# A change to a kernel

A Trainium2 kernel in Tile for eight cores. Each change is traced through the code before it is run; then its result is given, and at the end why.

## The inputs

From the reference program:

~~~python
D_MODEL = 1024
BATCH = 1
SEQ = 512
DEPTH = 1
D_FF = 2816
MLSTM_HEADS = 4
MLSTM_DQK = 128
MLSTM_DV = 256
MLSTM_CHUNK = 64
CONV_WIDTH = 4
FOX_HEADS = 16
FOX_DH = 64
FOX_BLOCK = 128
N_MOD = 9
EPS = 1e-6
MLSTM_QK = MLSTM_HEADS * MLSTM_DQK
MLSTM_V = MLSTM_HEADS * MLSTM_DV
FOX_W = FOX_HEADS * FOX_DH
MIX_SPLITS = (MLSTM_QK, MLSTM_QK, MLSTM_V, MLSTM_V, MLSTM_HEADS, MLSTM_HEADS, FOX_W, FOX_W, FOX_W, FOX_HEADS, D_MODEL, D_MODEL)
MIX_WIDTH = 2 * MLSTM_QK + 2 * MLSTM_V + 2 * MLSTM_HEADS + 3 * FOX_W + FOX_HEADS + 2 * D_MODEL
kernel_name = "hybrid_mlstm_fox_macaron_adaln"
_drawn_inputs = setup_float32
def setup_float32(seed: int = 0) -> dict:
    key = jax.random.key(0)
    ks = jax.random.split(key, 24)
    f32 = jnp.float32
    L = DEPTH
    D = D_MODEL
    def nrm(k, shape, scale):
        return jax.random.normal(k, shape, f32) * scale
    def gain(k, shape):
        return 1.0 + 0.05 * jax.random.normal(k, shape, f32)
    offs = _mix_offsets()
    b_mix = nrm(ks[9], (L, MIX_WIDTH), 0.02)
    b_mix = b_mix.at[:, offs[5]:offs[6]].add(jnp.linspace(3.0, 6.0, MLSTM_HEADS))
    b_mix = b_mix.at[:, offs[9]:offs[10]].add(jnp.linspace(2.0, 7.0, FOX_HEADS))
    return {
        "x": nrm(ks[0], (BATCH, SEQ, D), 1.0),
        "c": nrm(ks[1], (BATCH, D), 1.0),
        "w_ada": nrm(ks[2], (L, D, N_MOD * D), 0.5 * D ** -0.5),
        "b_ada": nrm(ks[3], (L, N_MOD * D), 0.02),
        "ffn1_norm_g": gain(ks[4], (L, D)),
        "ffn1_w_in": nrm(ks[5], (L, D, 2 * D_FF), D ** -0.5),
        "ffn1_w_out": nrm(ks[6], (L, D_FF, D), D_FF ** -0.5),
        "mix_norm_g": gain(ks[7], (L, D)),
        "w_mix": nrm(ks[8], (L, D, MIX_WIDTH), D ** -0.5),
        "b_mix": b_mix,
        "conv_w": nrm(ks[10], (L, CONV_WIDTH, 2 * MLSTM_QK), CONV_WIDTH ** -0.5),
        "conv_b": nrm(ks[11], (L, 2 * MLSTM_QK), 0.02),
        "mlstm_norm_g": gain(ks[12], (L, MLSTM_HEADS, MLSTM_DV)),
        "fox_q_norm_g": gain(ks[13], (L, FOX_HEADS, FOX_DH)),
        "fox_k_norm_g": gain(ks[14], (L, FOX_HEADS, FOX_DH)),
        "w_branch_a": nrm(ks[15], (L, MLSTM_V, D), MLSTM_V ** -0.5),
        "w_branch_b": nrm(ks[16], (L, FOX_W, D), FOX_W ** -0.5),
        "w_out": nrm(ks[17], (L, D, D), D ** -0.5),
        "ffn2_norm_g": gain(ks[18], (L, D)),
        "ffn2_w_in": nrm(ks[19], (L, D, 2 * D_FF), D ** -0.5),
        "ffn2_w_out": nrm(ks[20], (L, D_FF, D), D_FF ** -0.5),
    }
def setup_float32(seed=0):
    import zlib
    import numpy as np
    out = dict(_drawn_inputs(seed))
    spreads = {}
    factors = {'b_ada': 3.69,
     'ffn1_norm_g': 7.629,
     'mix_norm_g': 8.0,
     'conv_b': 64.0,
     'mlstm_norm_g': 44.7,
     'fox_q_norm_g': 8.0,
     'fox_k_norm_g': 8.0,
     'ffn2_norm_g': 7.689,
     'conv_w': 3.448}
    for name, (base, spread) in spreads.items():
        noise = np.random.default_rng([zlib.crc32(name.encode()), seed]).standard_normal(out[name].shape)
        drawn = base * np.exp(spread * noise) if base else spread * noise
        out[name] = __import__('jax').numpy.asarray(drawn.astype(out[name].dtype))
    for name, factor in factors.items():
        out[name] = (out[name] * factor).astype(out[name].dtype)
    return out
def setup_inputs():
    return {k: jnp.asarray(v).astype(jnp.bfloat16) for k, v in setup_float32(0).items()}
~~~

## The kernel

This version passes the check below. Parts that the changes do not touch are left out, as marked.

~~~python
import math
import concourse.bass as bass
from concourse import mybir
from concourse.masks import make_identity
BF = mybir.dt.bfloat16
HF = mybir.dt.float16
F32 = mybir.dt.float32
U32 = mybir.dt.uint32
I32 = mybir.dt.int32
AF = mybir.ActivationFunctionType
OP = mybir.AluOpType
AX = mybir.AxisListType
GROUPS = [list(range(8))]
CORES = ("core_a", "core_b", "hbm")
EPS = 1e-6
NEG = -1e30
BULK = 4
HT = 256
CH = ((0, 128), (128, 128), (256, 96))
def input_shard_spec():
    return {
        "ffn1_w_out": (None, CORES, None),
        "ffn2_w_out": (None, None, CORES),
        "w_out": (None, None, CORES),
    }
def kernel(tc, ins, outs):
    nc = tc.nc
    out = outs[0]
    pe, ve, sc, gp, sp = nc.tensor, nc.vector, nc.scalar, nc.gpsimd, nc.sync
    with (
        tc.sbuf_pool(name="wts", bufs=1) as wp,
        tc.sbuf_pool(name="keep", bufs=1) as kp,
        tc.sbuf_pool(name="tmp", bufs=2) as tp,
        tc.sbuf_pool(name="rows", bufs=1) as t1,
        tc.tile_pool(name="dram", bufs=1, space=bass.MemoryType.DRAM) as dp,
        tc.psum_pool(name="pmm", bufs=3) as pm,
        tc.psum_pool(name="psc", bufs=2) as pc,
        tc.psum_pool(name="pav", bufs=2) as pv,
        tc.psum_pool(name="psm", bufs=1) as pq,
    ):
        PE_ONLY = {mybir.EngineType.PE}
        ALL3 = {mybir.EngineType.PE, mybir.EngineType.DVE, mybir.EngineType.Activation}
        def small(shape, dt, name):
            t = pq.tile([128, 160], F32, name=name, tag="sm")
            if dt != F32:
                t = t[:].bitcast(dt)
            n = 1
            for i in shape[1:]:
                n *= i
            t = t[0:shape[0], 0:n]
            return t if len(shape) == 2 else t.rearrange("p (a b) -> p a b", a=shape[1])
        def mmt(name="mm"):
            return pm.tile([128, 512], F32, name=name, tag="mm")
        def exchange(dst, src, stream, a2a=False, pat=None):
            with tc.collective(replica_groups=GROUPS, shared_outs=[dst], sems=1, stream=stream) as cc:
                pat = {"rearrange": "R p S f -> S p R f"} if a2a else pat or {"repeat": "R p f -> S p R f"}
                inc = cc.remote_dma_broadcast_einops(dst, src, remote_sem=cc.sems[0], **pat)
                cc.wait_inc(cc.sems[0], inc, acquire=[dst])
        SYNC = mybir.DependencyInfo(mybir.DependencyClass.Sync, mybir.DependencyReason.DATA)
        big = []
        def bulk(dst, src, after=None):
            ins_ = sp.dma_start(out=dst, in_=src)
            if len(big) >= BULK:
                tc.add_manual_dep(ins_.ins, big[-BULK].ins.name, SYNC, reason="bulk loads in flight")
            if after is not None:
                tc.add_manual_dep(ins_.ins, after.ins.name, SYNC, reason="late loads")
            big.append(ins_)
            return ins_
        ones = kp.tile([128, 256], BF, name="ones")
        ve.memset(ones[:], 1.0)
        pid = sp.partition_id()
        onez = kp.tile([128, 16], F32, name="onez")
        ve.memset(onez[:], 0.0)
        ve.memset(onez[:, 8:9], 1.0)
        oneh = kp.tile([128, 8], F32, name="oneh")
        vc = kp.tile([8, 128], BF, name="vc")
        v1 = kp.tile([128, 128], BF, name="v1")
        v2 = kp.tile([128, 128], BF, name="v2")
        xt = [kp.tile([128, 1024], BF, name=f"xt{t}") for t in range(4)]
        sc.dma_start(out=vc[:], in_=ins["c"][0].rearrange("(k p) -> k p", p=128))
        for t in range(2):
            sc.dma_start(out=xt[t][:], in_=ins["x"][0, t * 128:(t + 1) * 128, :])
        ident = kp.tile([128, 128], BF, name="ident")
        make_identity(nc, ident[:])
        gp.dma_start(out=v1[0:72, :], in_=ins["b_ada"][0].rearrange("(k p) -> k p", p=128))
        for i, n in enumerate(("ffn1_norm_g", "mix_norm_g", "ffn2_norm_g")):
            gp.dma_start(out=v1[72 + 8 * i:80 + 8 * i, :], in_=ins[n][0].rearrange("(k p) -> k p", p=128))
        hid = nc.s_assert_within(pid >> 1, 0, 3, skip_runtime_bounds_check_because="core index is below 8")
        wada = ins["w_ada"][0].rearrange("(k p) c -> p k c", p=128)
        def load_ada(name, first, per, after=None):
            t = wp.tile([128, 8, per * 128], BF, name=name, tag=name if per == 2 else "wa")
            src = wada[:, :, bass.ds(pid * (per * 128) + first * 128, per * 128)]
            for k in range(0, 8, 4):
                bulk(t[:, k:k + 4, :], src[:, k:k + 4, :], after)
            return t
        def load_w_in(n, between=()):
            t = wp.tile([128, 8, 2, 352], BF, name="wi_" + n)
            src = ins[n][0].rearrange("(k p) c -> p k c", p=128)
            for j in range(2):
                for x_ in between if j else ():
                    bulk(*x_)
                for k in range(0, 8, 4):
                    bulk(t[:, k:k + 4, j, :], src[:, k:k + 4, bass.ds(pid * 352 + 2816 * j, 352)])
            return t
        def load_w_out(n):
            t = wp.tile([128, 3, 1024], BF, name="wo_" + n)
            for ci, (c0, m) in enumerate(CH):
                bulk(t[:m, ci, :], ins[n][0, c0:c0 + m, :])
            return t
        wa1 = load_ada("wa1", 0, 2)
        wi1 = load_w_in("ffn1_w_in", [(xt[t][:], ins["x"][0, t * 128:(t + 1) * 128, :]) for t in range(2, 4)])
        wo1 = load_w_out("ffn1_w_out")
        xo = kp.tile([128, 4, 128], BF, name="xo")
        sp.dma_start(out=xo[:], in_=ins["x"][0].rearrange("(t p) f -> p t f", p=128)[:, :, bass.ds(pid * 128, 128)])
        sp.dma_start(out=oneh[:], in_=onez[:, bass.ds(8 - pid, 8)])
        wa2 = load_ada("wa2", 16, 3)
        wmix = ins["w_mix"][0].rearrange("(k p) c -> p k c", p=128)
        bmix = ins["b_mix"]
        wT = wp.tile([128, 8, 4, 128], BF, name="wT")
        wK = wp.tile([128, 8, 768], BF, name="wK")
        graw = wp.tile([128, 9, 4], BF, name="graw")
        bK = wp.tile([128, 768], BF, name="bK")
        ve.memset(bK[:], 0.0)
        cbw = kp.tile([128, 2, 128], BF, name="cbw")
        ve.memset(cbw[:], 0.0)
        col_qm, col_km = hid * 128, hid * 128 + 512
        col_v0 = pid * 128 + 1024
        col_v1 = nc.s_assert_within((pid - (pid & 1) * 2) * 128 + 1152, 1024, 1920,
                                    skip_runtime_bounds_check_because="the other block of this pair")
        col_o, col_vf = pid * 128 + 2048, pid * 128 + 5128
        col_qf, col_kf = pid * 128 + 3080, pid * 128 + 4104
        col_ga, col_gb = pid * 128 + 6168, pid * 128 + 7192
        col_i, col_f, col_ff = hid + 3072, hid + 3076, pid * 2 + 6152
        for j, (c0, n) in enumerate(((col_i, 1), (col_f, 1), (col_ff, 2))):
            sp.dma_start(out=graw[:, 0:8, j:j + n], in_=wmix[:, :, bass.ds(c0, n)])
            sp.dma_start(out=graw[0:1, 8, j:j + n], in_=bmix[0:1, bass.ds(c0, n)])
        sp.dma_start(out=v2[0:4, :], in_=ins["conv_w"][0, :, bass.ds(hid * 128, 128)])
        sp.dma_start(out=v2[4:8, :], in_=ins["conv_w"][0, :, bass.ds(hid * 128 + 512, 128)])
        sp.dma_start(out=cbw[0:1, 0, :], in_=ins["conv_b"][0:1, bass.ds(hid * 128, 128)])
        sp.dma_start(out=cbw[0:1, 1, :], in_=ins["conv_b"][0:1, bass.ds(hid * 128 + 512, 128)])
        for j, c0 in enumerate((col_qm, col_km, col_ga, col_gb)):
            sp.dma_start(out=v2[8 + j:9 + j, :], in_=bmix[0:1, bass.ds(c0, 128)])
        for j, n in enumerate(("fox_q_norm_g", "fox_k_norm_g")):
            sp.dma_start(out=v2[12 + j:13 + j, :],
                         in_=ins[n].rearrange("a h d -> a (h d)")[0:1, bass.ds(pid * 128, 128)])
        for j, c0 in enumerate((col_qm, col_km)):
            for k in range(0, 8, 4):
                bulk(wT[:, k:k + 4, j, :], wmix[:, k:k + 4, bass.ds(c0, 128)])
        for o, c0, n in ((512, col_qf, 128), (640, col_kf, 128), (0, col_v0, 128), (128, col_v1, 128), (256, col_o, 128), (384, col_vf, 128)):
            for k in range(0, 8, 4):
                bulk(wK[:, k:k + 4, o:o + n], wmix[:, k:k + 4, bass.ds(c0, n)])
            sp.dma_start(out=bK[0:1, o:o + n], in_=bmix[0:1, bass.ds(c0, n)])
        gm = kp.tile([128, 128], BF, name="gm")
        sp.dma_start(out=gm[:], in_=ins["mlstm_norm_g"].rearrange("a h d -> a (h d)")[0:1, bass.ds(pid * 128, 128)]
                     .broadcast_to([128, 128]))
        for j, c0 in ((2, col_ga), (3, col_gb)):
            for k in range(0, 8, 4):
                bulk(wT[:, k:k + 4, j, :], wmix[:, k:k + 4, bass.ds(c0, 128)])
        def warm(n):
            ps = mmt("warm")
            for _ in range(n):
                pe.matmul(ps[:, 0:256], lhsT=ones[:, 0:128], rhs=ones[:], start=True, stop=True)
        man = tc.manual_schedule(engines=ALL3)
        man.__enter__()
        warm(14)
        identh = kp.tile([128, 128], HF, name="identh")
        ve.tensor_copy(out=identh[:], in_=ident[:])
        negh = kp.tile([128, 128], HF, name="negh")
        ve.memset(negh[:], -1.0)
        posh = kp.tile([128, 128], HF, name="posh")
        ve.memset(posh[:], 1.0)
        zerof = kp.tile([128, 256], F32, name="zerof")
        ve.memset(zerof[:], 0.0)
        def rsqrt(v, shape, name):
            p, n = shape
            y = tp.tile([128, n], F32, name="y_" + name, tag=f"rsy{n}")
            t = tp.tile([128, n], F32, name="t_" + name, tag=f"rst{n}")
            w = tp.tile([128, n], F32, name="w_" + name, tag=f"rsw{n}")
            ve.tensor_scalar(out=y[:p].bitcast(U32), in0=v.bitcast(U32), scalar1=1, scalar2=None,
                             op0=OP.logical_shift_right)
            ve.tensor_scalar(out=y[:p].bitcast(I32), in0=y[:p].bitcast(I32), scalar1=-1.0, scalar2=float(0x5F3759DF),
                             op0=OP.mult, op1=OP.add)
            ve.tensor_tensor(out=t[:p], in0=y[:p], in1=y[:p], op=OP.mult)
            ve.tensor_tensor(out=t[:p], in0=t[:p], in1=v, op=OP.mult)
            ve.scalar_tensor_tensor(out=w[:p], in0=t[:p], scalar=-10.0 / 3, in1=t[:p], op0=OP.add, op1=OP.mult)
            ve.scalar_tensor_tensor(out=y[:p], in0=w[:p], scalar=5.0, in1=y[:p], op0=OP.add, op1=OP.mult)
            return y[:p]
        RS = 0.375
        pst = small([128, 8], BF, "pstc")
        pe.transpose(pst[:], vc[:], ident[0:8, 0:8])
        cth = kp.tile([128, 8], F32, name="cth")
        sc.activation(out=cth[:], in_=pst[:], func=AF.Tanh, scale=0.5)
        csil = kp.tile([128, 8], BF, name="csil")
        chalf = kp.tile([128, 8], F32, name="chalf")
        ve.tensor_scalar(out=chalf[:], in0=pst[:], scalar1=0.5, scalar2=None, op0=OP.mult)
        ve.scalar_tensor_tensor(out=csil[:], in0=cth[:], scalar=1.0, in1=chalf[:], op0=OP.add, op1=OP.mult)
        mod = kp.tile([128, 72], F32, name="mod")
        def ada_mine(w, per, name, eng):
            ps = small([128, 8], F32, "ps_" + name)
            for b in range(per):
                for k in range(8):
                    pe.matmul(ps[:, b:b + 1], lhsT=w[:, k, b * 128:(b + 1) * 128], rhs=csil[:, k:k + 1],
                              start=(k == 0), stop=(k == 7))
            mine = kp.tile([128, per], F32, name="mine_" + name)
            if eng is sc:
                sc.activation(out=mine[:], in_=ps[:, 0:per], func=AF.Copy)
            else:
                ve.tensor_copy(out=mine[:], in_=ps[:, 0:per])
            every = kp.tile([128, 8, per], F32, name="every_" + name)
            exchange(every[:], mine[:], "ada")
            return every
        def ada_mod(every, first, per):
            ve.tensor_tensor(out=mod[:, first:first + 8 * per], in0=every[:].rearrange("p a b -> p (a b)"),
                             in1=v1t[:, first:first + 8 * per], op=OP.add)
        def scale_of(first, row, name):
            t = kp.tile([128, 8], F32, name=name)
            ve.scalar_tensor_tensor(out=t[:], in0=mod[:, first:first + 8], scalar=1.0, in1=v1t[:, row:row + 8],
                                    op0=OP.add, op1=OP.mult)
            return t
        def own(cols, mul, name):
            t = kp.tile([128, 1], F32, name=name)
            junk = tp.tile([128, 8], F32, name="ownj", tag="ownj")
            ve.tensor_tensor_reduce(out=junk[:], in0=cols, in1=oneh[:], scale=mul, scalar=0.0, op0=OP.mult, op1=OP.add,
                                    accum_out=t[:])
            return t
        def gate_of(first, mul, name):
            return own(mod[:, first:first + 8], mul, name)
        u1h = [kp.tile([128, 8, HT], HF, name=f"u1{h}", tag=f"u13{h}") for h in range(2)]
        def x_stat(h):
            ss = tp.tile([128, 2], F32, name="ss", tag="ss")
            sq = u1h[h][:, 0:4, :].rearrange("p a b -> p (a b)")
            sc.activation(out=sq, in_=xt[2 * h][:], func=AF.Square, accum_out=ss[:, 0:1])
            sq = u1h[h][:, 4:8, :].rearrange("p a b -> p (a b)")
            ve.tensor_tensor_reduce(out=sq, in0=xt[2 * h + 1][:], in1=xt[2 * h + 1][:], scale=1.0, scalar=0.0,
                                    op0=OP.mult, op1=OP.add, accum_out=ss[:, 1:2])
            ve.tensor_scalar(out=ss[:], in0=ss[:], scalar1=1.0 / 1024, scalar2=EPS, op0=OP.mult, op1=OP.add)
            rs = rsqrt(ss[:], [128, 2], f"x{h}")
            dgs = []
            for j in range(2):
                dg = tp.tile([128, 128], HF, name="dg", tag=f"dg{j}")
                ve.tensor_scalar(out=dg[:], in0=identh[:], scalar1=rs[:, j:j + 1], scalar2=RS, op0=OP.mult, op1=OP.mult)
                dgs.append(dg)
            return dgs
        def x_norm(h, dgs):
            for k2 in range(4):
                ps = (pc.tile([128, 512], F32, name="xT", tag="sc") if k2 % 2 else
                      pv.tile([128, 512], F32, name="xT", tag="av"))
                for i in range(2):
                    k = 2 * k2 + i
                    for j in range(2):
                        pe.matmul(ps[:, i * HT + j * 128:i * HT + (j + 1) * 128],
                                  lhsT=xt[2 * h + j][:, k * 128:(k + 1) * 128], rhs=dgs[j][:], start=True, stop=True)
                for i in range(2):
                    k = 2 * k2 + i
                    dst, src = u1h[h][:, k, :], ps[:, i * HT:(i + 1) * HT]
                    if k2 % 2:
                        sc.activation(out=dst, in_=src, func=AF.Identity, scale=A1[:, k:k + 1], bias=mod[:, k:k + 1])
                    else:
                        ve.tensor_scalar(out=dst, in0=src, scalar1=A1[:, k:k + 1], scalar2=mod[:, k:k + 1],
                                         op0=OP.mult, op1=OP.add)
        dgA = x_stat(0)
        ev1 = ada_mine(wa1, 2, "a1", sc)
        pst = small([128, 128], BF, "pst")
        pe.transpose(pst[:, 0:96], v1[0:96, :], ident[0:96, 0:96])
        v1t = kp.tile([128, 96], F32, name="v1t")
        ve.tensor_copy(out=v1t[:], in_=pst[:, 0:96])
        ada_mod(ev1, 0, 2)
        A1 = scale_of(8, 72, "A1")
        x_norm(0, dgA)
        warm(6)
        dgB = x_stat(1)
        def ffn_up(rhs, wi, name, hooks={}, send=None):
            hid_t = tp.tile([128, 3, HT], HF, name="hid_" + name, tag="hid")
            pss, ths, got = [mmt() for _ in CH], [], []
            def cols(w, ci):
                if send is not None and ci < 2:
                    return w[:, 0:256].rearrange("p (c i) -> p i c", i=2)[:, ci, :]
                return w[:, CH[ci][0]:CH[ci][0] + CH[ci][1]]
            for j in range(2):
                for ci, (c0, n) in enumerate(CH):
                    if (j, ci) in hooks:
                        hooks[j, ci]()
                    ps = pss[ci]
                    for k in range(8):
                        pe.matmul(ps[:n, j * HT:(j + 1) * HT], lhsT=cols(wi[:, k, j, :], ci), rhs=rhs(k),
                                  start=(k == 0), stop=(k == 7))
                    if j == 0:
                        th = t1.tile([128, HT], F32, name="th", tag=f"th{ci}")
                        ths.append(th)
                        sc.activation(out=th[:n], in_=ps[:n, 0:HT], func=AF.Tanh, scale=0.5)
                        ve.scalar_tensor_tensor(out=th[:n], in0=th[:n], scalar=1.0, in1=ps[:n, 0:HT], op0=OP.add,
                                                op1=OP.mult)
                    else:
                        ve.scalar_tensor_tensor(out=hid_t[:n, ci, :], in0=ths[ci][:n], scalar=1.0 / 16,
                                                in1=ps[:n, HT:2 * HT], op0=OP.mult, op1=OP.mult)
                        if send is not None:
                            t = (tp.tile([128, 8, HT], HF, name="hg", tag="rcv") if ci == 2 else
                                 kp.tile([128, 8, HT], HF, name=f"hg{ci}", tag=f"ya{send}{ci}"))
                            got.append(t)
                            exchange(t[:n], hid_t[:n, ci, :], f"{'hfh'[ci]}{send}")
            return hid_t if send is None else got
        def ffn_down(h, hid_t, wo, name):
            send = tp.tile([128, 8, HT], BF, name="snd_" + name, tag="snd")
            for c2 in range(4):
                ps = mmt()
                for j in range(2):
                    c = 2 * c2 + j
                    for ci, (_, n) in enumerate(CH):
                        pe.matmul(ps[:, j * HT:(j + 1) * HT], lhsT=wo[:n, ci, c * 128:(c + 1) * 128],
                                  rhs=hid_t[:n, ci, :], start=(ci == 0), stop=(ci == 2))
                src = ps[:].rearrange("p (j i) -> p j i", j=2)
                dst = send[:, 2 * c2:2 * c2 + 2, :]
                if c2 % 2:
                    sc.activation(out=dst, in_=src, func=AF.Copy)
                else:
                    ve.tensor_copy(out=dst, in_=src)
            recv = tp.tile([128, 8, HT], BF, name="rcv_" + name, tag="rcv")
            exchange(recv[:], send[:], f"h{h}", a2a=True, pat={"rearrange": "R p S i -> S p R i"})
            return recv
        def summed(recv, name):
            ps = pv.tile([128, HT], F32, name="sum_" + name, tag="av")
            for r in range(8):
                pe.matmul(ps[:], lhsT=ident[:], rhs=recv[:, r, :], start=(r == 0), stop=(r == 7))
            return ps
        def down_tile(name):
            return pv.tile([128, HT], F32, name="down_" + name, tag="av")
        def down_chunk(ps, got, wo, ci):
            n = CH[ci][1]
            for r in range(8):
                pe.matmul(ps[:], lhsT=wo[:n, r, ci, :], rhs=got[ci][:n, r, :], start=(ci == 0 and r == 0),
                          stop=(ci == 2 and r == 7))
        def residual(h, ps, gate, out):
            ve.scalar_tensor_tensor(out=out, in0=ps[:], scalar=gate[:, 0:1], in1=resv[h], op0=OP.mult, op1=OP.add)
        nrm = [{}, {}]
        def norm_send(h, A, name):
            xs = tp.tile([128, HT], BF, name="us", tag="us")
            ve.tensor_scalar(out=xs[:], in0=resv[h], scalar1=A[:, 0:1], scalar2=None, op0=OP.mult)
            xa = kp.tile([128, 8, HT], BF, name="xa_" + name, tag=f"xa{h}")
            exchange(xa[:], xs[:], f"h{h}")
            sq = tp.tile([128, HT], BF, name="nsq", tag="nsq")
            sc.activation(out=sq[:], in_=resv[h], func=AF.Square)
            nrm[h] = dict(xa=xa, sq=sq, name=name)
        def norm_stat(h):
            sq, name = nrm[h]["sq"], nrm[h]["name"]
            st = small([128, 2], F32, "st_" + name)
            for tt in range(2):
                pe.matmul(st[:, tt:tt + 1], lhsT=sq[:, tt * 128:(tt + 1) * 128], rhs=ones[:, 0:1], start=True, stop=True)
            ss = tp.tile([128, 2], F32, name="nss", tag="nss")
            ve.tensor_copy(out=ss[:], in_=st[:])
            sa = nrm[h]["sa"] = kp.tile([128, 8, 2], F32, name="sa_" + name)
            exchange(sa[:], ss[:], f"f{h}")
        def norm_scale(h):
            sa, name = nrm[h]["sa"], nrm[h]["name"]
            v = tp.tile([128, 2], F32, name="nv", tag="nv")
            ve.tensor_reduce(out=v[:], in_=sa[:].rearrange("p r t -> p t r"), axis=AX.X, op=OP.add)
            ve.tensor_scalar(out=v[:], in0=v[:], scalar1=1.0 / 1024, scalar2=EPS, op0=OP.mult, op1=OP.add)
            rs = rsqrt(v[:], [128, 2], name)
            dgs = nrm[h]["dgs"] = []
            for j in range(2):
                dg = tp.tile([128, 128], HF, name="dg", tag=f"dg{j}")
                ve.tensor_scalar(out=dg[:], in0=identh[:], scalar1=rs[:, j:j + 1], scalar2=RS, op0=OP.mult, op1=OP.mult)
                dgs.append(dg)
        def norm_bc(h):
            ps = nrm[h]["bc"] = pv.tile([128, HT], F32, name="nbc", tag="av")
            for j in range(2):
                pe.matmul(ps[:, j * 128:(j + 1) * 128], lhsT=ones[:, 0:128], rhs=nrm[h]["dgs"][j][:], start=True, stop=True)
        def norm_u(h, sh, tag):
            xa, name = nrm[h]["xa"], nrm[h]["name"]
            rb = tp.tile([128, HT], HF, name="nrb", tag="nrb")
            ve.tensor_copy(out=rb[:], in_=nrm[h]["bc"][:])
            u = kp.tile([128, 8, HT], HF, name="u_" + name, tag=f"{tag}{h}")
            for k0 in (0, 4):
                ve.tensor_tensor(out=u[:, k0:k0 + 4, :], in0=xa[:, k0:k0 + 4, :],
                                 in1=rb[:].unsqueeze(1).broadcast_to([128, 4, HT]), op=OP.mult)
                for k in range(k0, k0 + 4):
                    if k % 2:
                        sc.activation(out=u[:, k, :], in_=u[:, k, :], func=AF.Identity, bias=sh[:, k:k + 1])
                    else:
                        ve.tensor_scalar(out=u[:, k, :], in0=u[:, k, :], scalar1=sh[:, k:k + 1], scalar2=None, op0=OP.add)
            return u
        maskq = kp.tile([128, 128], BF, name="maskq")
        gp.memset(maskq[:], 0.0)
        gp.affine_select(out=maskq[:], in_=maskq[:], compare_op=OP.is_ge, fill=NEG, base=0,
                         pattern=[[-1, 128]], channel_multiplier=1)
        maskk = kp.tile([128, 128], BF, name="maskk")
        gp.memset(maskk[:], 0.0)
        gp.affine_select(out=maskk[:], in_=maskk[:], compare_op=OP.is_ge, fill=NEG, base=0,
                         pattern=[[1, 128]], channel_multiplier=-1)
        nsel = kp.tile([128, 1], F32, name="nsel")
        ve.tensor_tensor(out=nsel[:], in0=ident[:, 1:2], in1=ident[:, 33:34], op=OP.add)
        ve.tensor_tensor(out=nsel[:], in0=nsel[:], in1=ident[:, 65:66], op=OP.add)
        wG = kp.tile([128, 9, 128], BF, name="wG")
        ve.memset(wG[:], 0.0)
        zc = [kp.tile([128, 3 + 512], BF, name=f"zc{j}") for j in range(2)]
        qk = [kp.tile([128, 512], BF, name=f"qk{j}") for j in range(2)]
        Q = [kp.tile([128, 512], HF, name=f"Q{j}") for j in range(2)]
        K = [kp.tile([128, 512], HF, name=f"K{j}") for j in range(2)]
        for j in range(2):
            gp.memset(zc[j][:, 0:3], 0.0)
        for j, (f0, x0, z0, z1) in enumerate(((64, 96, 64, 128), (0, 32, 0, 64))):
            gp.memset(Q[j][z0:z1, :], 0.0)
            gp.memset(Q[j][f0:f0 + 2, :], 1.0)
            gp.memset(K[j][z0:z1, :], 0.0)
            gp.memset(K[j][x0:x0 + 1, :], 1.0)
        KR = (slice(0, 97), slice(0, 128))
        vm = kp.tile([128, 4, 257], HF, name="vm")
        vf = kp.tile([128, 4, 2, 65], HF, name="vf")
        gp.memset(vm[:, :, 256:257], 1.0)
        gp.memset(vf[:, :, :, 64:65], 1.0)
        so = kp.tile([128, 4, 128], HF, name="so")
        tg = kp.tile([128, 2, 512], HF, name="tg")
        Frow = kp.tile([128, 512], F32, name="Frow")
        Mrow = kp.tile([128, 512], F32, name="Mrow")
        acol = kp.tile([128, 4], F32, name="acol")
        emc = kp.tile([128, 4], F32, name="emc")
        v2t = kp.tile([128, 14], F32, name="v2t")
        diag = kp.tile([128, 8, 128], BF, name="diag")
        hb = kp.tile([128, 2], F32, name="hb")
        gq = kp.tile([128, 1], F32, name="gq")
        def mixer_setup():
            pst = small([128, 128], BF, "pst3")
            pe.transpose(pst[:, 0:14], v2[0:14, :], ident[0:14, 0:14])
            ve.tensor_copy(out=v2t[:], in_=pst[:, 0:14])
            for j in range(8):
                sc.activation(out=diag[:, j, :], in_=ident[:], func=AF.Copy, scale=v2t[:, j:j + 1])
            ve.tensor_scalar(out=hb[:], in0=v2t[:, 10:12], scalar1=0.5, scalar2=None, op0=OP.mult)
            ve.tensor_scalar(out=gq[:], in0=v2t[:, 12:13], scalar1=0.125, scalar2=None, op0=OP.mult)
            for p0, j in ((32, 1), (96, 0), (64, 2), (0, 3)):
                gp.tensor_copy(out=wG[:, 0:8, p0:p0 + 2], in_=graw[:, 0:8, j:j + 1].broadcast_to([128, 8, 2]))
                gp.tensor_copy(out=wG[0:1, 8, p0:p0 + 2], in_=graw[0:1, 8, j:j + 1].broadcast_to([1, 2]))
        hidA = ffn_up(lambda k: u1h[0][:, k, :], wi1, "f10")
        ev2 = ada_mine(wa2, 3, "a2", ve)
        rcvA = ffn_down(0, hidA, wo1, "f10")
        x_norm(1, dgB)
        res = kp.tile([128, 512], F32, name="res")
        resv = [res[:, h * HT:(h + 1) * HT] for h in range(2)]
        pst = pc.tile([128, 512], BF, name="pst2", tag="sc")
        for t in range(4):
            pe.transpose(pst[:, t * 128:(t + 1) * 128], xo[:, t, :], ident[:])
        ve.tensor_copy(out=res[:], in_=pst[:])
        mods, u2 = [], []
        def sum_a():
            ps = summed(rcvA, "f10")
            ada_mod(ev2, 16, 3)
            mods.extend((gate_of(16, 4.0, "G1"), own(scale_of(32, 80, "A2f")[:], 1.0, "A2")))
            residual(0, ps, mods[0], resv[0])
            norm_send(0, mods[1], "n20")
# ... lines 448 to 454 left out
        def gates_mm(h):
            u = u2[h]
            z = mmt("gz")
            for k in range(8):
                pe.matmul(z[:, 0:HT], lhsT=wG[:, k, :], rhs=u[:, k, :], start=(k == 0), stop=False)
            pe.matmul(z[:, 0:HT], lhsT=wG[:, 8, :], rhs=ones[:, 0:HT], start=False, stop=True)
            zi = t1.tile([128, HT], F32, name="gzi", tag="gzi")
            sc.activation(out=zi[:], in_=z[:, 0:HT], func=AF.Copy)
            return zi
        rows = [{}, {}]
        def gates_ln(h, zi):
            na = t1.tile([128, HT], F32, name="gna", tag="gna")
            ve.scalar_tensor_tensor(out=na[:], in0=zi[:], scalar=-1.0, in1=zi[:], op0=OP.mult, op1=OP.min)
            sc.activation(out=na[:], in_=na[:], func=AF.Exp)
            sc.activation(out=na[:], in_=na[:], func=AF.Ln, bias=1.0)
            rows[h].update(zi=zi, na=na)
        def gates_sum(h):
            hs = slice(h * HT, (h + 1) * HT)
            ls = t1.tile([128, HT], F32, name="gls", tag="gls")
            ve.scalar_tensor_tensor(out=ls[:], in0=rows[h]["zi"][:], scalar=0.0, in1=rows[h]["na"][:], op0=OP.min,
                                    op1=OP.subtract)
            ini = 0.0 if h == 0 else Frow[:, HT - 1:HT]
            ve.tensor_tensor_scan(out=Frow[:, hs], data0=ls[:], data1=zerof[:], initial=ini, op0=OP.add, op1=OP.add)
            hi = t1.tile([128, HT], HF, name="ghi", tag="ghi")
            sc.activation(out=hi[0:66], in_=Frow[0:66, hs], func=AF.Copy)
            rows[h].update(hi=hi)
        def gates_max(h):
            hs = slice(h * HT, (h + 1) * HT)
            a = t1.tile([128, HT], F32, name="ga", tag="ga")
            r = slice(32, 34)
            ve.tensor_tensor(out=a[r], in0=rows[h]["zi"][96:98], in1=Frow[r, hs], op=OP.subtract)
            ini = 0.0 if h == 0 else Mrow[r, HT - 1:HT]
            ve.tensor_tensor_scan(out=Mrow[r, hs], data0=a[r], data1=a[r], initial=ini, op0=OP.max, op1=OP.max)
            him = t1.tile([128, HT], HF, name="ghim", tag="ghim")
            hia = t1.tile([128, HT], HF, name="ghia", tag="ghia")
            sc.activation(out=hia[r], in_=a[r], func=AF.Copy)
            sc.activation(out=him[r], in_=Mrow[r, hs], func=AF.Copy)
            rows[h].update(a=a, him=him, hia=hia)
        def gates_parts(h):
            hs = slice(h * HT, (h + 1) * HT)
            r = slice(32, 34)
            q = rows[h]
            q["parts"] = []
            for n, x, f in (("gM", q["him"], Mrow[r, hs]), ("gA", q["hia"], q["a"][r]), ("gF", q["hi"], Frow[r, hs])):
                t = t1.tile([128, HT], HF, name=n, tag=n)
                ve.scalar_tensor_tensor(out=t[r], in0=x[r], scalar=nsel[r], in1=f, op0=OP.mult, op1=OP.subtract)
                q["parts"].append(t)
        def gates_k(h):
            hs = slice(h * HT, (h + 1) * HT)
            for j, rr in ((0, slice(64, 66)), (1, slice(0, 2))):
                ve.scalar_tensor_tensor(out=K[j][rr, hs], in0=rows[h]["hi"][rr], scalar=nsel[rr], in1=Frow[rr, hs],
                                        op0=OP.mult, op1=OP.subtract)
        def gate_cols(h):
            r = slice(32, 34)
            nM, na, nF = rows[h]["parts"]
            pcol = small([128, 4], F32, "pcol")
            for j in range(2):
                js = slice(j * 128, (j + 1) * 128)
                pe.matmul(pcol[:, j:j + 1], lhsT=na[r, js], rhs=negh[r, 0:1], start=True, stop=True)
                pe.matmul(pcol[:, 2 + j:3 + j], lhsT=nF[r, js], rhs=negh[r, 0:1], start=True, stop=False)
                pe.matmul(pcol[:, 2 + j:3 + j], lhsT=nM[r, js], rhs=negh[r, 0:1], start=False, stop=True)
            ve.tensor_scalar(out=acol[:, 2 * h:2 * h + 2], in0=pcol[:, 0:2], scalar1=math.log(0.25 / math.sqrt(128.0)),
                             scalar2=None, op0=OP.add)
            sc.activation(out=emc[:, 2 * h:2 * h + 2], in_=pcol[:, 2:4], func=AF.Exp, scale=-1.0)
        def project_qk(h):
            u = u2[h]
            ps = mmt()
            for j in range(2):
                for k in range(8):
                    pe.matmul(ps[:, j * HT:(j + 1) * HT], lhsT=wT[:, k, j, :], rhs=u[:, k, :],
                              start=(k == 0), stop=(k == 7))
            return ps
        def zc_copy(h, ps):
            for j in range(2):
                sc.activation(out=zc[j][:, 3 + h * HT:3 + (h + 1) * HT], in_=ps[:, j * HT:(j + 1) * HT],
                              func=AF.Identity, bias=v2t[:, 8 + j:9 + j])
        fox, xqs = [None, None], [None, None]
        def tok_mm(h, tt, c0, n):
            ps = mmt()
            u = u2[h]
            for k in range(8):
                i_ = pe.matmul(ps[:, 0:n], lhsT=u[:, k, tt * 128:(tt + 1) * 128], rhs=wK[:, k, c0:c0 + n],
                               start=(k == 0), stop=False)
            pe.matmul(ps[:, 0:n], lhsT=ones[:, 0:128], rhs=bK[:, c0:c0 + n], start=False, stop=True)
            return ps, i_
        def tok_qk(h, tt):
            if tt == 0:
                fox[h] = (tp.tile([128, 2, 4], F32, name="fss", tag="fss"), [])
            return tok_mm(h, tt, 512, 256)
        def tok_qk_post(h, tt, p2):
            ss, qkn = fox[h]
            sq = tp.tile([128, 256], F32, name="fsq", tag="fsq")
            sc.activation(out=sq[:], in_=p2[:, 0:256], func=AF.Square)
            zf = tp.tile([128, 256], F32, name="zf", tag="zf")
            sc.activation(out=zf[:], in_=p2[:, 0:256], func=AF.Copy)
            ve.tensor_reduce(out=ss[:, tt, :], in_=sq[:].rearrange("p (a d) -> p a d", a=4), axis=AX.X, op=OP.add)
            qkn.append(zf)
        def tok_v(h, tt):
            return tok_mm(h, tt, 0, 512)[0]
        def tok_v_post(h, tt, p1):
            T = 2 * h + tt
            to = tp.tile([128, 128], HF, name="to", tag="to")
            sc.activation(out=to[:], in_=p1[:, 256:384], func=AF.Tanh, scale=0.5)
            sc.activation(out=vf[:, T, :, 0:64], in_=p1[:, 384:512].rearrange("p (a d) -> p a d", a=2), func=AF.Copy)
            sc.activation(out=vm[:, T, 0:256], in_=p1[:, 0:256], func=AF.Copy)
            ve.scalar_tensor_tensor(out=so[:, T, :], in0=to[:], scalar=1.0, in1=gm[:], op0=OP.add, op1=OP.mult)
        def conv_mm(h):
            pss = []
            for j in range(2):
                ps = mmt()
                for i in range(4):
                    pe.matmul(ps[:, 0:HT], lhsT=diag[:, 4 * j + i, :], rhs=zc[j][:, h * HT + i:h * HT + i + HT],
                              start=(i == 0), stop=False)
                pe.matmul(ps[:, 0:HT], lhsT=cbw[:, j, :], rhs=ones[:], start=False, stop=True)
                pss.append(ps)
            return pss
        def conv_post(h, pss):
            hs = slice(h * HT, (h + 1) * HT)
            ths = []
            for j in range(2):
                th = tp.tile([128, HT], BF, name="cth2", tag="cth2")
                sc.activation(out=th[:], in_=pss[j][:, 0:HT], func=AF.Tanh, scale=0.5)
                ths.append(th)
            for j in range(2):
                ve.scalar_tensor_tensor(out=qk[j][:, hs], in0=ths[j][:], scalar=1.0, in1=pss[j][:, 0:HT], op0=OP.add,
                                        op1=OP.mult)
        def project_gg(h):
            u = u2[h]
            hs = slice(h * HT, (h + 1) * HT)
            ps = mmt()
            for j in range(2):
                for k in range(8):
                    pe.matmul(ps[:, j * HT:(j + 1) * HT], lhsT=wT[:, k, 2 + j, :], rhs=u[:, k, :],
                              start=(k == 0), stop=(k == 7))
            return ps
        def gg_post(h, ps):
            hs = slice(h * HT, (h + 1) * HT)
            for j in range(2):
                sc.activation(out=tg[:, j, hs], in_=ps[:, j * HT:(j + 1) * HT], func=AF.Tanh, scale=0.5,
                              bias=hb[:, j:j + 1])
        def fox_qk(h):
            ss, qkn = fox[h]
            v = tp.tile([128, 8], F32, name="fv", tag="fv")
            ve.tensor_scalar(out=v[:], in0=ss[:].rearrange("p a b -> p (a b)"), scalar1=1.0 / 64, scalar2=EPS,
                             op0=OP.mult, op1=OP.add)
            rs = rsqrt(v[:], [128, 8], f"fx{h}")
            xqs[h] = []
            for tt in range(2):
                xq = tp.tile([128, 4, 64], HF, name="xq", tag="xq")
                xqs[h].append(xq)
                ve.scalar_tensor_tensor(out=xq[:], in0=rs[:, 4 * tt:4 * tt + 4].unsqueeze(2).broadcast_to([128, 4, 64]),
                                        scalar=RS, in1=qkn[tt][:].rearrange("p (a d) -> p a d", a=4),
                                        op0=OP.mult, op1=OP.mult)
        def fox_t(h):
            hs = slice(h * HT, (h + 1) * HT)
            pt = pc.tile([128, 2, HT], HF, name="pt", tag="sc")
            for tt in range(2):
                xq = xqs[h][tt]
                for j in range(2):
                    pe.transpose(pt[:, j, tt * 128:(tt + 1) * 128],
                                 xq[:, 2 * j:2 * j + 2, :].rearrange("p a d -> p (a d)"), identh[:])
            return pt
        def fox_t_post(h, pt):
            hs = slice(h * HT, (h + 1) * HT)
            for j, rr in ((0, slice(0, 64)), (1, slice(64, 128))):
                sc.activation(out=K[j][rr, hs], in_=pt[rr, 1, :], func=AF.Copy, scale=v2t[rr, 13:14])
            for j, rr in ((0, slice(0, 64)), (1, slice(64, 128))):
                ve.tensor_scalar(out=Q[j][rr, hs], in0=pt[rr, 0, :], scalar1=gq[rr], scalar2=None, op0=OP.mult)
        mcs, pTs, fTs, ys_ = [None] * 2, [None] * 2, [None] * 2, [None] * 2
        def fox_max(h):
            mc = mcs[h] = tp.tile([128, 4], HF, name="mc", tag="mc")
            for j in range(2):
                for tt in range(2):
                    T = 2 * h + tt
                    n = (T + 1) * 128
                    ps = pc.tile([128, 512], F32, name="s1", tag="sc")
                    pe.matmul(ps[:, 0:n], lhsT=Q[j][KR[j], T * 128:(T + 1) * 128], rhs=K[j][KR[j], 0:n],
                              start=True, stop=False)
                    pe.matmul(ps[:, n - 128:n], lhsT=ident[:], rhs=maskq[:], start=False, stop=True)
                    ve.tensor_reduce(out=mc[:, 2 * j + tt:2 * j + tt + 1], in_=ps[:, 0:n], axis=AX.X, op=OP.max,
                                     negate=True)
        def mlstm_scores(h):
# ... lines 637 to 645 left out
            for s in range(nb):
                d = tp.tile([128, HT], BF, name="dm", tag="dm")
                ps = pc.tile([128, 512], F32, name="s2", tag="sc")
# ... lines 649 to 660 left out
                p = t1.tile([128, HT], BF, name=f"pm{s}", tag=f"pm{s}")
                ve.tensor_tensor(out=p[:, lo:HT], in0=ps[:, lo:HT], in1=d[:, lo:HT], op=OP.mult)
                pT.append(p)
        def fox_max_rows(h):
            hs = slice(h * HT, (h + 1) * HT)
            pr = small([128, HT], HF, "pr")
            for j, r0 in ((0, 96), (1, 32)):
                for tt in range(2):
                    pe.transpose(pr[r0:r0 + 1, tt * 128:(tt + 1) * 128], mcs[h][:, 2 * j + tt:2 * j + tt + 1], identh[:])
                ve.tensor_copy(out=Q[j][r0:r0 + 1, hs], in_=pr[r0:r0 + 1, :])
        mv = [{}, {}]
        def mv_mm(h):
            ys_[h] = tp.tile([128, 2, 256], HF, name="y", tag="y")
            av = mv[h]["av"] = []
            for tt in range(2):
                ps = pv.tile([128, 512], F32, name="av", tag="av")
                T = 2 * h + tt
                for s in range(T + 1):
                    pe.matmul(ps[:, 0:257], lhsT=pTs[h][s][:, tt * 128:(tt + 1) * 128], rhs=vm[:, s, :],
                              start=(s == 0), stop=(s == T))
                av.append(ps)
        def mv_den(h):
            av = mv[h]["av"]
            den = tp.tile([128, 2], F32, name="den", tag="den")
            for tt in range(2):
                ve.tensor_copy(out=den[:, tt:tt + 1], in_=av[tt][:, 256:257])
            cc = mv[h]["cc"] = tp.tile([128, 2], F32, name="cc", tag="cc")
# ... lines 688 to 690 left out
            hss = mv[h]["hss"] = tp.tile([128, 2], F32, name="hss", tag="hss")
            for tt in range(2):
                sq = tp.tile([128, 256], BF, name="hsq", tag="hsq")
                sc.activation(out=sq[:], in_=av[tt][:, 0:256], func=AF.Square, scale=cc[:, tt:tt + 1],
                              accum_out=hss[:, tt:tt + 1])
        def mv_y(h):
            av, cc, hss = mv[h]["av"], mv[h]["cc"], mv[h]["hss"]
            y = ys_[h]
            ve.tensor_scalar(out=hss[:], in0=hss[:], scalar1=1.0 / 256, scalar2=EPS, op0=OP.mult, op1=OP.add)
            rs = rsqrt(hss[:], [128, 2], f"h{h}")
            ve.scalar_tensor_tensor(out=cc[:], in0=rs, scalar=0.5 * RS, in1=cc[:], op0=OP.mult, op1=OP.mult)
            for tt in range(2):
                ve.scalar_tensor_tensor(out=y[:, tt, 0:128], in0=av[tt][:, 0:128], scalar=cc[:, tt:tt + 1],
                                        in1=so[:, 2 * h + tt, :], op0=OP.mult, op1=OP.mult)
        def fox_scores(h, heads=(0, 1)):
            fT = fTs[h] = fTs[h] or [[], []]
            for j in heads:
                for s in range(2 * h + 2):
                    lo = 128 if s == 2 * h + 1 else 0
                    ps = pc.tile([128, 512], F32, name="s3", tag="sc")
# ... lines 711 to 714 left out
                    p = t1.tile([128, HT], BF, name=f"pf{j}{s}", tag=f"pf{j}{s}")
                    sc.activation(out=p[:, lo:HT], in_=ps[:, lo:HT], func=AF.Exp)
                    fT[j].append(p)
        def fox_values(h):
            y = ys_[h]
            for tt in range(2):
                T = 2 * h + tt
                ps = (pc.tile([128, 2, 65], F32, name="fav", tag="sc") if tt else small([128, 2, 65], F32, "fav"))
# ... lines 723 to 726 left out
                rc = tp.tile([128, 2], F32, name="rc", tag="rc")
                ve.reciprocal(out=rc[:], in_=ps[:, :, 64])
                ve.tensor_tensor(out=y[:, tt, 128:256].rearrange("p (a d) -> p a d", a=2), in0=ps[:, :, 0:64],
                                 in1=rc[:].unsqueeze(2).broadcast_to([128, 2, 64]), op=OP.mult)
        yas = [[None, None], [None, None]]
        def gather_y(h, j):
            y = ys_[h]
            yt = pc.tile([128, HT], HF, name="yt", tag="sc")
            for tt in range(2):
                pe.transpose(yt[:, tt * 128:(tt + 1) * 128], y[:, tt, j * 128:(j + 1) * 128], identh[:])
            ys = tp.tile([128, HT], HF, name="ys", tag=f"ys{j}")
            ve.tensor_copy(out=ys[:], in_=yt[:])
            yas[h][j] = kp.tile([128, 8, HT], HF, name=f"ya{h}{j}")
            exchange(yas[h][j][:], ys[:], (f"h{h}", f"f{h}")[j])
        merged = [None, None]
        def merge_branch(h, j):
            if j == 0:
                merged[h] = mmt()
            ps = merged[h]
            for k in range(8):
                pe.matmul(ps[:, j * HT:(j + 1) * HT], lhsT=wbr[:, j, k, :], rhs=yas[h][j][:, k, :],
                          start=(k == 0), stop=(k == 7))
        def merge(h):
            hs = slice(h * HT, (h + 1) * HT)
            ps = merged[h]
            m0 = tp.tile([128, HT], F32, name="m0", tag="fsq")
            m1 = tp.tile([128, HT], F32, name="m1", tag="zf")
            mg = tp.tile([128, HT], HF, name="mg", tag="mg")
            ve.scalar_tensor_tensor(out=m0[:], in0=tg[:, 0, hs], scalar=1.0, in1=ps[:, 0:HT], op0=OP.add, op1=OP.mult)
            ve.scalar_tensor_tensor(out=m1[:], in0=tg[:, 1, hs], scalar=1.0, in1=ps[:, HT:512], op0=OP.add, op1=OP.mult)
            ve.tensor_tensor(out=mg[:], in0=m0[:], in1=m1[:], op=OP.add)
            return mg
        def merge_send(h, mg):
            mga = tp.tile([128, 8, HT], HF, name="mga", tag="rcv")
            exchange(mga[:], mg[:], f"h{h}")
            return mga
        def merge_out(h, mga):
            ps = pv.tile([128, HT], F32, name="mo", tag="av")
            for k in range(8):
                pe.matmul(ps[:], lhsT=wout[:, k, :], rhs=mga[:, k, :], start=(k == 0), stop=(k == 7))
            residual(h, ps, G2, resv[h])
        def finish(h, ps):
            x3 = tp.tile([128, HT], BF, name="x3", tag="x3")
            residual(h, ps, G3, x3[:])
            return x3
        def finish_out(h, x3):
            pt = pc.tile([128, 2, 128], BF, name="ot", tag="sc")
            for tt in range(2):
                pe.transpose(pt[:, tt, :], x3[:, tt * 128:(tt + 1) * 128], ident[:])
            os_ = tp.tile([128, 2, 128], BF, name="os", tag="os")
            ve.tensor_copy(out=os_[:], in_=pt[:])
            oa = kp.tile([128, 2, 8, 128], BF, name=f"oa{h}", tag=f"u2{h}")
            exchange(oa[:], os_[:], f"h{h}", pat={"repeat": "R p t f -> S p t R f"})
            for tt in range(2):
                t0 = h * HT + tt * 128
                sp.dma_start(out=out[0, t0:t0 + 128, :].rearrange("p (r f) -> p r f", r=8), in_=oa[:, tt])
        man.__exit__(None, None, None)
        man = tc.manual_schedule(engines={mybir.EngineType.PE})
        man.__enter__()
# ... lines 786 to 793 left out
        wbr = tp.tile([128, 2, 8, 128], BF, name="wbr", tag="snd")
# ... lines 795 to 798 left out
        wout = tp.tile([128, 8, 128], BF, name="wout", tag="snd")
        bulk(wout[:], ins["w_out"][0].rearrange("(k p) f -> p k f", p=128))
        wi2 = load_w_in("ffn2_w_in")
        wo2 = wp.tile([128, 8, 3, 128], BF, name="wo2")
# ... lines 803 to 873 left out
        mgA = merge(0)
        man.__exit__(None, None, None)
        man = tc.manual_schedule(engines=ALL3)
        man.__enter__()
# ... lines 878 to 893 left out
        def out_b():
            merge_out(1, mgaB)
            norm_send(1, A3, "n31")
# ... lines 897 to 902 left out
        def last_a():
            down_chunk(dA, gotA, wo2, 2)
            fin.append(finish(0, dA))
# ... lines 906 to 914 left out
        finish_out(1, finish(1, dB))
        man.__exit__(None, None, None)
~~~

## The check

Each version is built for the chip and then run in the instruction-level simulator with its race detector on. The run must end, and the outputs must be finite and agree with the reference within bounds. A version can fail by a data race, a semaphore race, a deadlock, NaN or inf, wrong values, a read of memory that it has not written, or a refusal by the build. The simulator fills memory that was never written with NaN and refuses most reads of bytes that still belong to an earlier tile. Tile gives a tile its slot at its first write; tiles of one tag take their slots in the order in which the code first writes them, while other ready work may be reordered; a deadlock over slots is found when the kernel is built. The race detector takes semaphore waits and drains, with what follows from them, as order. Queue order serves between TensorE's matmuls and transposes, except in the row-tile case below; on another engine it does not order a compute instruction's write after an earlier compute instruction's read, whatever the distance. It also counts as data races, when nothing orders them, two engines on one PSUM bank and 32-partition quadrant, reads included; two matmuls from different row tiles of one tiling mode into one bank and quadrant; and two Pool instructions in which different Q7 cores both read or both write the same 16 partitions, the cores being counted from each operand's start partition. A wait on an engine's compute instruction covers its earlier compute instructions. Most reads of SBUF or PSUM bytes last written under another tensor's name are refused, padding included.

## Change 1, to the kernel above

~~~diff
--- before.py
+++ after.py
@@ -174,18 +174,9 @@
         def rsqrt(v, shape, name):
             p, n = shape
             y = tp.tile([128, n], F32, name="y_" + name, tag=f"rsy{n}")
-            t = tp.tile([128, n], F32, name="t_" + name, tag=f"rst{n}")
-            w = tp.tile([128, n], F32, name="w_" + name, tag=f"rsw{n}")
-            ve.tensor_scalar(out=y[:p].bitcast(U32), in0=v.bitcast(U32), scalar1=1, scalar2=None,
-                             op0=OP.logical_shift_right)
-            ve.tensor_scalar(out=y[:p].bitcast(I32), in0=y[:p].bitcast(I32), scalar1=-1.0, scalar2=float(0x5F3759DF),
-                             op0=OP.mult, op1=OP.add)
-            ve.tensor_tensor(out=t[:p], in0=y[:p], in1=y[:p], op=OP.mult)
-            ve.tensor_tensor(out=t[:p], in0=t[:p], in1=v, op=OP.mult)
-            ve.scalar_tensor_tensor(out=w[:p], in0=t[:p], scalar=-10.0 / 3, in1=t[:p], op0=OP.add, op1=OP.mult)
-            ve.scalar_tensor_tensor(out=y[:p], in0=w[:p], scalar=5.0, in1=y[:p], op0=OP.add, op1=OP.mult)
+            gp.tensor_scalar(out=y[:p], in0=v, scalar1=-0.5, scalar2=None, op0=OP.pow)
             return y[:p]
-        RS = 0.375
+        RS = 1.0
         pst = small([128, 8], BF, "pstc")
         pe.transpose(pst[:], vc[:], ident[0:8, 0:8])
         cth = kp.tile([128, 8], F32, name="cth")
~~~

### Trace

1. The diff has two hunks in one place.
   - `rsqrt`: the tiles `t` (tags `rst2`, `rst8`) and `w` (tags `rsw2`, `rsw8`) and six `ve` instructions go. One `gp.tensor_scalar(out=y[:p], in0=v, scalar1=-0.5, ..., op0=OP.pow)` comes in. It touches `y` (tags `rsy2`, `rsy8`, pool `tp`, two slots each) and the caller's `v`.
   - `RS = 0.375` becomes `RS = 1.0`. It is used in `x_stat`, `norm_scale`, `fox_qk` and `mv_y`.

2. Does the new constant fit the new function? The old code forms a guess y0, then t = y0·y0·v and w = (t − 10/3)·t, and returns y0·(w + 5). At t = 1 the bracket is 1 − 3.3333 + 5 = 2.6667, and 2.6667 · 0.375 = 1. The old return was therefore 8/3 of the inverse root, and RS removed that factor. The new return is v^(−0.5) itself, so the factor must be 1.

3. Does each printed user multiply by RS exactly once?
   - `x_stat`: `scalar1=rs[:, j:j + 1], scalar2=RS` on `identh`, giving a diagonal of rs·1.0.
   - `norm_scale`: the same form.
   - `fox_qk`: `scalar=RS` between the broadcast `rs` and `qkn`.
   - `mv_y`: `scalar=0.5 * RS`, now 0.5, times `cc`. Previously this was 0.1875 · (8/3) = 0.5 times the root.

   All four printed callers of `rsqrt` carry RS, and no printed use of RS lacks an `rsqrt`. The products keep their size, so the HF tiles `dg`, `xq` and `y` see the old ranges. The old error of the polynomial step disappears, which moves values towards the reference.

4. Can the power produce NaN or inf? The inputs are `ss`, `v`, `v` and `hss`, each a sum of squares times 1/1024, 1/64 or 1/256 plus `EPS`. The smallest possible value is 1e-6, whose result is 1000. Even on a row with zero activity the base is positive, so a negative or zero base cannot occur. All columns are written first: `ss[:, 0:1]` by the ScalarE accumulator and `ss[:, 1:2]` by the VectorE one; `nv` whole by `tensor_reduce`; `fv` whole from `fss`, whose two rows `tt = 0, 1` come from `tok_qk_post`; `hss` by the loop over `tt`. The calls of `tok_qk_post` lie in omitted lines, but the same data was consumed by the old code at the same point.

5. Are the operands legal for GpSimd? The Trainium skill's page on PSUM says that GpSimd cannot touch PSUM at all, so each `v` must be traced. `ss` is `tp.tile`, `nv` is `tp.tile`, `fv` is `tp.tile`, `hss` is `tp.tile`; `y` is `tp.tile`. `tp` is an `sbuf_pool`. All operands are F32 [128, 2] or [128, 8], start at partition 0, and have matching shapes. The bitcasts to U32 and I32 have gone, so no integer arithmetic in fp32 remains. Whether the Pool instruction accepts `pow` as its ALU operation the Trainium skill does not say. This stays a residual risk, without a printed line that refuses it.

6. Is the new cross-engine chain ordered? Take `x_stat(0)`: VectorE writes `ss` in place, Pool reads `ss` and writes `y`, VectorE reads `rs[:, 0:1]` and `rs[:, 1:2]` for `dg0` and `dg1`. All are tracked tile accesses outside any critical section, so Tile emits a semaphore wait from VectorE to Pool and another back. In `mv_y` the chain runs `hss` (VectorE) to `y` (Pool) to `cc` (VectorE), with the same tracking. Before the change the chain lay on one engine; now both crossings have tracked producers.

7. Can Pool instructions race with each other on core ownership? Core k takes partitions counted from the operand's start. Every new instruction starts at partition 0 and spans 128, so core k reads and writes 16k to 16k+15 of both operands, and two pow instructions on one `rsy2` slot use the same cores for the same partitions. Other printed Pool compute writes `maskq`, `maskk`, `zc`, `Q`, `K`, `vm`, `vf` and `wG`, some at starts 32, 64 or 96. The instructions with odd starts keep their old relations to each other. No new pair of two pow instructions shares 16 partitions across different cores.

8. Do the slots rotate safely? `rsy2` has two slots. The printed `rsqrt` calls of width 2 are x0, x1, the norm calls and h0, h1. First trip: x0 takes slot 0, x1 takes slot 1. The third call takes slot 0 and must wait until VectorE has read x0's `y` for both `dg` tiles. Those reads precede it by far in the VectorE order. A middle call waits likewise on the call two back; the last does so too. `rsy8` serves only fx0 and fx1, one slot each. The `v` tiles (`ss`, `nv`, `fv`, `hss`) are released after the Pool read, which is one more reader for Tile to wait on when the tag comes round.

9. Can moving this onto Pool close a cycle? `man = tc.manual_schedule(engines=ALL3)` fixes PE, DVE and Activation, and leaves Pool to the scheduler. A cycle would need a pow that waits on something later than its own consumer. The pow needs `v`, written by an earlier VectorE instruction in program order, and a slot released by earlier VectorE reads. Its consumer `dg`, `xq` or `cc` follows it in code. Pool neighbours, such as the mask fills and the `gp.tensor_copy` of `graw` in `mixer_setup`, need loads or earlier fills, none of which needs a later `dg`. Every edge added points forward in program order, so a topological order exists. All eight cores run the same code, so an exchange between them does not see a different order per core.

10. What goes with the removed block? Six VectorE instructions over `y`, `t`, `w` vanish together with waits among themselves; no other printed line reads `t` or `w` under those names. `ve` instructions that follow read `y` and gain a wait on Pool. SBUF shrinks by the four tags, so no sum is needed. The VectorE and GpSimd port lock costs time only.

11. Weighing: scale, sign of the base, memories, slots and ordering all hold on the printed lines. The riskiest new access is VectorE's read of `rs` in the `dg` line after a Pool write; Tile's tracked dependency through `y` closes it, `return y[:p]` handing on the same tile. The remaining doubt is a build refusal of `pow` on Pool, not shown by any line. The forecast is that the version passes.

Verdict before the run: it passes the check (chance of passing: 80 in 100).

### Result

The version was refused by the build.

~~~text
AssertionError: tensor_scalar on nc.gpsimd: op0=pow and op1=bypass must each be one of bypass, add, subtract, mult, max, min, is_equal, is_gt, is_ge, is_le, is_lt, the Pool engine's TENSOR_SCALAR op set (neuron-cc: NCC_IXCG966 "Instruction engine check failed (Pool)"; a bit-vector op pair is a Vector-engine-only form there, NCC_IBIR766). not_equal and the bit-vector ops run on nc.vector.tensor_scalar; divide, pow, mod and abs_max on neither engine's tensor_scalar
~~~

## Trying a fix

The message refuses `op0=pow` on `nc.gpsimd`; its `op1=bypass` is in the listed set, so `pow` alone is the fault. The change's single `gp.tensor_scalar` in `rsqrt` brings it in, and the build stops there, at the first call, `x_stat(0)`. Step 5 left this legality open. The message puts `pow` on neither engine's `tensor_scalar`, so writing `ve` for `gp` would not help. A repair must still return v^(-0.5), because `RS = 1.0` expects the unscaled root at all four users. ScalarE can form it as exp(-0.5 · ln v): `gates_ln` already uses `AF.Ln` and `AF.Exp`, and `gate_cols` uses `AF.Exp` with an immediate scale. Mending `rsqrt` mends every caller. No other printed line uses `pow`, and no other printed `gp` line is a `tensor_scalar`.

~~~diff
--- before.py
+++ after.py
@@ -175,5 +175,6 @@
             p, n = shape
             y = tp.tile([128, n], F32, name="y_" + name, tag=f"rsy{n}")
-            gp.tensor_scalar(out=y[:p], in0=v, scalar1=-0.5, scalar2=None, op0=OP.pow)
+            sc.activation(out=y[:p], in_=v, func=AF.Ln)
+            sc.activation(out=y[:p], in_=y[:p], func=AF.Exp, scale=-0.5)
             return y[:p]
         RS = 1.0
~~~

Both functions are already built elsewhere in this kernel, and every base is at least 1e-6, so the logarithm is finite and the result at most 1000. The two new ScalarE instructions follow the writer of `v` and precede the readers of `y` in code order, so under `ALL3` every new wait points backward. The four dropped tags stay dropped. The remaining risks are table rounding, small beside the old polynomial's error, and a fault that the refusal hid. A pass is likely. Chance of passing: 90 in 100.

The patched version passed the check.

The run confirms that the refusal is gone and that the outputs stay within bounds; the patched version was not run on a chip. It shows neither how exact the new root is nor that its error is "small beside the old polynomial's error". The patch cures the fault. It gives up the change's single instruction and its placement on Pool, since ScalarE now makes two passes in `rsqrt`; `RS = 1.0` and the removal of the polynomial stay.

## Why change 1 failed

The rule that decides the case is that each engine accepts its own set of ALU operations for each instruction, and the build checks a call against that set. The rule comes from the assertion itself. Before the change, `rsqrt` stayed inside what VectorE accepts: a shift, multiplies and adds made the inverse root, so no instruction had to form a power.

On a chip. The build refuses this version, so no program exists and nothing reaches a chip.

The trace in hindsight. Step 5 went wrong. It looked at the right instruction and asked the right question, then left the operation itself as "a residual risk, without a printed line that refuses it". Memory, dtype, shape and start partition were tested; the operation was not. Step 1 also miscounts: the printed diff has one hunk, not two, which does not bear on the result.

The printed code gave a warning. The old `rsqrt` built the inverse root on VectorE from `OP.logical_shift_right`, the constant `0x5F3759DF` and a polynomial, and the version before the change uses `pow` on no printed line. The new call was thus the only printed use of that operation, on an engine whose printed compute is `memset`, `affine_select` and `tensor_copy`, beside the call to `make_identity`. That shows an untried pairing but does not prove a refusal; the op set itself comes from the message. The patched version instead takes `AF.Ln` and `AF.Exp`, which `gates_ln` already used.

The constants in steps 2 and 3 recount correctly: 8/3 times 0.375 is 1, and 0.1875 times 8/3 is 0.5.

To carry over. When a change moves arithmetic to another engine or brings in a new ALU operation, check that operation against the op set of that exact instruction on that engine: `pow` is refused in `tensor_scalar` on both Pool and VectorE, while a ScalarE `AF.Ln` followed by `AF.Exp` with scale -0.5 passed here.
